# A change to a kernel

A Trainium2 kernel in raw Bass for eight cores. Each change is traced through the code before it is run; then its result is given, and at the end why.

## The inputs

From the reference program:

~~~python
D_MODEL = 2048
BATCH = 4
SEQ = 2048
DEPTH = 1
CHUNK = 64
HG_HEADS = 8
HG_DK = 128
HG_DV = 128
HG_WIDTH = HG_HEADS * HG_DV
AT_HEADS = 16
AT_DH = 64
AT_WIDTH = AT_HEADS * AT_DH
LEFT_CHUNKS = 8
BAND = (LEFT_CHUNKS + 1) * CHUNK
REL_CLIP = 256
N_REL = 2 * REL_CLIP + 1
D_FF = 4 * D_MODEL
N_BRANCH = 2
EPS = 1e-6
D_IN = 4 * HG_WIDTH + 3 * AT_WIDTH + N_BRANCH * D_MODEL
SPLIT_POINTS = (HG_WIDTH, 2 * HG_WIDTH, 3 * HG_WIDTH, 4 * HG_WIDTH,
                4 * HG_WIDTH + AT_WIDTH, 4 * HG_WIDTH + 2 * AT_WIDTH, 4 * HG_WIDTH + 3 * AT_WIDTH)
def setup_inputs(seed: int = 0) -> dict:
    key = jax.random.key(seed)
    ks = jax.random.split(key, 13)
    f32 = jnp.float32
    x = jax.random.normal(ks[0], (BATCH, SEQ, D_MODEL), f32)
    w_in = jax.random.normal(ks[1], (DEPTH, D_MODEL, D_IN), f32) * D_MODEL ** -0.5
    lb_logits = jax.random.normal(ks[2], (DEPTH + 1, HG_WIDTH), f32)
    hg_norm_w = 1.0 + 0.02 * jax.random.normal(ks[3], (DEPTH, HG_DV), f32)
    rel_bias = 0.1 * jax.random.normal(ks[4], (DEPTH, AT_HEADS, N_REL), f32)
    w_branch_a = jax.random.normal(ks[5], (DEPTH, HG_WIDTH, D_MODEL), f32) * HG_WIDTH ** -0.5
    w_branch_b = jax.random.normal(ks[6], (DEPTH, AT_WIDTH, D_MODEL), f32) * AT_WIDTH ** -0.5
    w_out = jax.random.normal(ks[7], (DEPTH, D_MODEL, D_MODEL), f32) * D_MODEL ** -0.5
    norm_mix_w = 1.0 + 0.02 * jax.random.normal(ks[8], (DEPTH, D_MODEL), f32)
    norm_mlp_w = 1.0 + 0.02 * jax.random.normal(ks[9], (DEPTH, D_MODEL), f32)
    w_up = jax.random.normal(ks[10], (DEPTH, D_MODEL, D_FF), f32) * D_MODEL ** -0.5
    w_down = jax.random.normal(ks[11], (DEPTH, D_FF, D_MODEL), f32) * D_FF ** -0.5
    norm_final_w = 1.0 + 0.02 * jax.random.normal(ks[12], (D_MODEL,), f32)
    return {"x": x, "w_in": w_in, "lb_logits": lb_logits, "hg_norm_w": hg_norm_w,
            "rel_bias": rel_bias, "w_branch_a": w_branch_a, "w_branch_b": w_branch_b,
            "w_out": w_out, "norm_mix_w": norm_mix_w, "norm_mlp_w": norm_mlp_w,
            "w_up": w_up, "w_down": w_down, "norm_final_w": norm_final_w}
~~~

## The kernel

This version passes the check below. Parts that the changes do not touch are left out, as marked.

~~~python
from contextlib import ExitStack
import numpy as np
import concourse.bass as bass
import concourse.mybir as mybir
from concourse.bass_utils import run_bass_kernel_spmd
F32 = mybir.dt.float32
BF16 = mybir.dt.bfloat16
AF = mybir.ActivationFunctionType
ALU = mybir.AluOpType
NEG = -30000.0
EPS = 1e-6
QS = 128.0 ** -0.5
SC = 64.0 ** -0.5
SB_LO = 16512
SB_HI = 229344
class Lay:
    def __init__(self, nc):
        self.nc = nc
        self.off = SB_LO
    def room(self, nbytes):
        at = (self.off + 63) // 64 * 64
        self.off = at + nbytes
        assert self.off <= SB_HI, self.off
        return at
    def put(self, name, shape, dtype, at=None):
        n = int(np.prod(shape))
        size = n * (2 if dtype == BF16 else 4)
        if at is None:
            at = self.room(size)
        assert at + size <= SB_HI, (name, at, size)
        t = self.nc.alloc_sbuf_tensor_at(name, [128, n], dtype, offset=at)
        ap = t[:, :]
        if len(shape) == 2:
            ap = ap.rearrange("p (a b) -> p a b", b=shape[1])
        elif len(shape) == 3:
            ap = ap.rearrange("p (a b c) -> p a b c", b=shape[1], c=shape[2])
        return ap
def build_nc():
    nc = bass.Bass("TRN2", target_bir_lowering=False)
    def din(name, shape):
        return nc.dram_tensor(name, shape, F32, kind="ExternalInput").ap()
# ... lines 42 to 55 left out
    rbt_d = din("rbt", [128, 16, 384])
    crep_d = din("crep", [128, 16])
    hb_d = din("hbias", [128, 1])
    out_d = nc.dram_tensor("out", [1024, 2048], F32, kind="ExternalOutput").ap()
    L = Lay(nc)
# ... lines 61 to 69 left out
    lb = L.put("lb", [8], F32)
    oml = L.put("oml", [8], F32)
# ... lines 72 to 77 stand in the diff
    H_off = L.room(32768)
    uT_h0 = L.put("uT_h0", [16, 512], BF16, at=H_off)
    uT_h1 = L.put("uT_h1", [16, 512], BF16, at=H_off + 16384)
    uT_own = L.put("uT_own", [16, 1024], BF16)
    top = L.off
    V_hg = L.put("V_hg", [16, 1024], BF16, at=top)
    L.off = top + 32768
# ... lines 85 to 91 left out
    L.off = top
    hres = L.put("hres", [8, 2048], F32)
    yaT = L.put("yaT", [8, 1024], BF16, at=top + 49152)
    top3 = L.off
    ybT = L.put("ybT", [8, 1024], BF16)
    top2 = L.off
    L.off = top + 32768
# ... lines 99 to 103 left out
    L.off = top3
# ... lines 105 to 109 left out
    Sb = [L.put("Sb_%s" % c, [8, 128], BF16, at=P_off + 2048 * i) for i, c in enumerate("ab")]
    eb_off = L.off
    f_eb = [L.put("f_eb_%s" % c, [512], F32) for c in "abc"]
    h_th = [L.put("h_th_%s" % c, [512], F32, at=(eb_off + 63) // 64 * 64 + 2048 * i) for i, c in enumerate("ab")]
    tok_off = L.off
    b_tok = [L.put("b_tok_%s" % c, [4, 128], BF16) for c in "ab"]
    b_As = [L.put("b_As_%s" % c, [512], BF16) for c in "ab"]
    h_kh = [L.put("h_kh_%s" % c, [512], BF16, at=tok_off + 1024 * i) for i, c in enumerate("ab")]
    h_kt = [L.put("h_kt_%s" % c, [4, 128], BF16, at=tok_off + 2048 + 1024 * i) for i, c in enumerate("ab")]
    b_os = L.put("b_os", [512], BF16)
    S0 = L.put("S0", [8, 128], F32)
    L.off = H_off
    T_s = [L.put("T_s_%s" % c, [8, 128], F32) for c in "ab"]
    f_om = [L.put("f_om_%s" % c, [512], F32) for c in "ab"]
    f_os = L.put("f_os", [512], F32)
    f_en = L.put("f_en", [512], F32)
    assert L.off <= H_off + 16384
    L.off = top
# ... lines 128 to 141 stand in the diff
    Vext.append(L.put("Vext_b", [12, 4, 65], BF16))
    PT.append(L.put("PT_b", [2, 640], BF16))
    assert L.off <= H_off + 16384
    assert L.off <= top + 49152
    L.off = top2
# ... lines 147 to 152 stand in the diff
    hn = [L.put("hn_%s" % c, [2048], BF16) for c in "ab"]
    junk5 = L.put("junk5", [2048], BF16)
# ... lines 155 to 161 left out
    slots.append(L.put("wslot_d", [16, 512], BF16, at=H_off))
    hid = [L.put("hid_%s" % c, [4, 1024], BF16, at=H_off + 16384 + 8192 * i) for i, c in enumerate("ab")]
    wrep = L.put("wrep", [2048], F32, at=top3)
    ost = [L.put("ost_%s" % c, [2048], F32, at=H_off + 32768 + 8192 * i) for i, c in enumerate("abcd")]
    U_F, U_HG, U_AT, U_GT, U_OUT, U_MLP, NU = 2, 4, 12, 18, 34, 39, 71
    def slot_of(u):
        if u < 38:
            return u % 3
# ... lines 170 to 181 stand in the diff
        held[slot_of(u)] += 16
        w_count.append(held[slot_of(u)])
    def t_before(n):
        return 15 * (n // 2) + 8 * (n % 2)
    with ExitStack() as es:
        ps = es.enter_context(nc.psum_tensor("ps", [128, 4096], F32))
        bk = [ps[:, 512 * i:512 * (i + 1)] for i in range(8)]
        def sem(name):
            return es.enter_context(nc.semaphore(name))
        w_in_s = [sem("w_landed_%s" % c) for c in "abcd"]
        c_dma, c_pool, c_dve, c_act = sem("c_dma"), sem("c_pool"), sem("c_dve"), sem("c_act")
        x_in = [sem("x_in_%s" % c) for c in "abcd"]
        wmix_in = sem("wmix_in")
        n_ssq, n_sd, n_rstd, n_xn, n_tp, n_ea, n_ed = [sem("n_" + c) for c in ("ssq", "sd", "rstd", "xn", "tp", "ea", "ed")]
        v_p, v_a, v_d = sem("v_p"), sem("v_a"), sem("v_d")
        hp_f, hp_tr, hp_s = sem("hp_f"), sem("hp_tr"), sem("hp_s")
        ha_th, ha_kt = sem("ha_th"), sem("ha_kt")
        hd_g, hd_P, hd_k, hd_s, hd_one = sem("hd_g"), sem("hd_P"), sem("hd_k"), sem("hd_s"), sem("hd_one")
        (p_q, p_f, p_g, p_tr, p_u, p_A, p_o, p_ms) = [sem("p_" + c) for c in ("q", "f", "g", "tr", "u", "A", "o", "ms")]
        (a_th, a_sq, a_sg, a_lg, a_eb, a_en, a_tok, a_os, a_ln, a_rs) = [
# ... lines 202 to 208 stand in the diff
        g_p, ga_g, gd_a, gd_b, gd_m = sem("g_p"), sem("ga_g"), sem("gd_a"), sem("gd_b"), sem("gd_m")
        h_in = [sem("h_in_%d" % t) for t in range(8)]
        wmlp_in = sem("wmlp_in")
        o_p, o_d = sem("o_p"), sem("o_d")
        m_ssq, m_sd, m_rstd, m_hn, m_tp, m_ea, m_ed = [sem("m_" + c) for c in ("ssq", "sd", "rstd", "hn", "tp", "ea", "ed")]
        u_p, u_r, u_h, y_p, y_d = sem("u_p"), sem("u_r"), sem("u_h"), sem("y_p"), sem("y_d")
        f_w, f_sq2, f_sd2, f_rs2, f_o = sem("f_w"), sem("f_sq2"), sem("f_sd2"), sem("f_rs2"), sem("f_o")
        out_s = [sem("out_%s" % c) for c in "abcd"]
# ... lines 217 to 222 left out
        def seg_of(u, s):
            f = slots[slot_of(u)].rearrange("p k c -> p (k c)")
            return [f[:, s * 2048 + k * 128:s * 2048 + (k + 1) * 128] for k in range(16)]
        def chain(e, out, lhs, rhs, done):
            for i in range(len(lhs)):
                ins = e.matmul(out, lhsT=lhs[i], rhs=rhs[i], start=i == 0, stop=i == len(lhs) - 1)
            ins.then_inc(done, 1)
        def sync_program(e):
# ... lines 231 to 234 left out
            for dst, src in ((lbl, lbl_d), (hgw, hgw_d), (crep, crep_d), (hb, hb_d)):
                e.dma_start(out=dst, in_=src).then_inc(c_dma, 16)
            for i in range(1, 16):
# ... lines 238 to 249 stand in the diff
                e.dma_start(out=hres[:, t, :], in_=xw[1024 + t * 128:1152 + t * 128, :]).then_inc(h_in[t], 16)
            e.dma_start(out=wmlp, in_=wmlp_d).then_inc(wmlp_in, 16)
# ... lines 252 to 258 left out
        def weight_loads(e, u):
            sl, done = slots[slot_of(u)], w_in_s[slot_of(u)]
            if u < U_AT:
                w, i, n = (w_v, u, 8192) if u < U_F else (w_f, u - U_F, 8192) if u < U_HG else (w_hg, u - U_HG, 6144)
                e.dma_start(out=sl.rearrange("p k c -> p (k c)")[:, 0:n], in_=w[i, :, :]).then_inc(done, 16)
            elif u < U_GT:
                e.dma_start(out=sl.rearrange("p k c -> p (k c)"), in_=w_at[u - U_AT, :, :]).then_inc(done, 16)
            elif u < U_OUT:
                e.dma_start(out=sl.rearrange("p k c -> p (k c)")[:, 0:6144], in_=w_gate[u - U_GT, :, :]).then_inc(done, 16)
            elif u < U_MLP:
# ... lines 269 to 272 left out
        def wait_unit_used(e, u):
            if u < U_F:
                e.wait_ge(v_p, 31 + u)
            elif u < U_HG:
                e.wait_ge(hp_f, 8 * (u - U_F + 1))
# ... lines 278 to 286 stand in the diff
                e.wait_ge(u_p, 8 * ((u - U_MLP) // 2 + 1))
            else:
                e.wait_ge(y_p, 8 * ((u - U_MLP) // 2 + 1))
        def pool_program(e):
# ... lines 291 to 321 left out
            for n in range(16):
# ... lines 323 to 328 left out
                else:
                    e.wait_ge(d_T, t_before(n))
                    e.tensor_tensor(out=Sb[par][:, 0, :], in0=T_s[1 - par][:, 7, :],
                                    in1=f_eb[(n - 1) % 3][:, 511:512].broadcast_to([128, 128]), op=ALU.mult).then_inc(l_sb, 1)
                ebc = f_eb[n % 3].rearrange("p (c t) -> p c t", t=64)
                e.wait_ge(a_eb, n + 1)
                for c0, c1 in ((0, 4), (4, 7)):
                    e.wait_ge(d_T, t_before(n) + c1)
                    e.tensor_tensor(out=Sb[par][:, c0 + 1:c1 + 1, :], in0=T_s[par][:, c0:c1, :],
                                    in1=ebc[:, c0:c1, 63:64].broadcast_to([128, c1 - c0, 128]), op=ALU.mult).then_inc(l_sb, 1)
# ... lines 339 to 343 left out
                if n == 11:
                    e.memset(Vext[0][:, :, :, 64:65], 1.0).then_inc(tp_i, 1)
            pool_ya(e, 15)
            e.wait_ge(l_ya, 16)
            e.memset(Vext[1][:, :, :, 64:65], 1.0).then_inc(tp_i, 1)
# ... lines 349 to 355 stand in the diff
            for u in range(21, 38):
                wait_unit_used(e, u - 3)
# ... lines 358 to 364 left out
        def pool_ya(e, n):
            e.wait_ge(d_om, n + 1)
            e.wait_ge(a_sg, n + 1)
            e.tensor_tensor(out=yaT[:, n // 2, (n % 2) * 512:(n % 2) * 512 + 512], in0=f_om[n % 2], in1=f_sg[n % 3],
                            op=ALU.mult).then_inc(l_ya, 1)
        def pe_transpose(e, i):
            e.wait_ge(n_xn, i + 1)
            for half, drained in ((0, n_ea), (1, n_ed)):
# ... lines 373 to 375 left out
                for f in range(8):
                    g = 8 * half + f
                    ins = e.transpose(out=bt[:, f * 128:(f + 1) * 128], in_=xn[i % 2][:, g * 128:(g + 1) * 128], identity=ident_b)
                ins.then_inc(n_tp, 1)
        def tile_cols(i):
            uT, t0 = ublk(i // 4)
            return uT, slice(t0 + (i % 4) * 128, t0 + (i % 4) * 128 + 128)
        def pe_values(e, i):
            uT, ts = tile_cols(i)
# ... lines 385 to 398 left out
        def pe_hist_tr(e, m):
# ... lines 400 to 405 left out
            for j in range(4):
                ins = e.transpose(out=bt[:, j * 128:(j + 1) * 128], in_=h_kh[m % 2][:, j * 128:(j + 1) * 128], identity=ident_b)
            ins.then_inc(hp_tr, 1)
        def pe_hist_s(e, m):
# ... lines 410 to 413 left out
            for j in range(4):
                ins = e.matmul(bk[4 + h % 2][:, 0:128], lhsT=h_kt[m % 2][:, j, :], rhs=V_hg[:, 4 * b + j, h * 128:(h + 1) * 128],
# ... lines 416 to 434 left out
        def own_proj(e, n, s, b, done, part=(0, 16)):
# ... lines 436 to 449 left out
        def pe_q(e, n, part=(0, 16)):
# ... lines 451 to 462 left out
        def pe_tr_A(e, n):
# ... lines 464 to 474 left out
            for j in range(4):
                ins = e.transpose(out=bt[:, j * 128:(j + 1) * 128], in_=kT[:, j * 128:(j + 1) * 128], identity=ident_b)
            ins.then_inc(p_tr, 1)
            for j in range(4):
                cs = slice(j * 128, (j + 1) * 128)
                ins = e.matmul(bk[4][:, cs], lhsT=kT[:, cs], rhs=qT[:, cs], start=True, stop=True)
            ins.then_inc(p_A, 1)
        def pe_u(e, n):
# ... lines 483 to 486 left out
            for c in range(8 - b):
                j, rows = c // 2, slice(c % 2 * 64, c % 2 * 64 + 64)
                ins = e.matmul(bk[5 + c % 2][:, j * 128:(j + 1) * 128], lhsT=b_tok[n % 2][rows, j, :],
                               rhs=V_hg[rows, 8 + 4 * b + j, h * 128:(h + 1) * 128], start=True, stop=True)
            ins.then_inc(p_u, 1)
        def pe_o(e, n):
# ... lines 493 to 497 left out
            for j in range(4):
                e.matmul(bk[7][:, j * 128:(j + 1) * 128], lhsT=V_hg[:, 8 + 4 * b + j, h * 128:(h + 1) * 128],
                         rhs=b_As[n % 2][:, j * 128:(j + 1) * 128], start=True, stop=False)
                for c in (2 * j, 2 * j + 1):
                    ins = e.matmul(bk[7][:, c * 64:(c + 1) * 64], lhsT=Sb[n % 2][:, c, :], rhs=b_qT[n % 2][:, c * 64:(c + 1) * 64],
# ... lines 503 to 509 left out
        def pe_own(e):
# ... lines 511 to 521 left out
            for n in range(16):
                pe_tr_A(e, n)
# ... lines 524 to 603 stand in the diff
                    rows = slice(hh * 64, hh * 64 + 64)
                    out = bk[hh][:, o * 128:(o + 1) * 128] if o < 3 else bk[2 + hh][:, (o - 3) * 128:(o - 2) * 128]
                    ins = e.matmul(out, lhsT=akT[j % 2][rows, kt * 128:(kt + 1) * 128], rhs=aqT[j % 2][rows, qt * 128:(qt + 1) * 128],
                                   start=True, stop=True)
            ins.then_inc(t_s, 1)
        def pe_weighted(e, P):
            j, qt = P // 8, P % 8
# ... lines 611 to 620 stand in the diff
                                   rhs=Vext[j // 2 % 2][:, qt + 4 - o, 2 * (j % 2) + hh, :], start=o == 0, stop=o == 4)
            ins.then_inc(t_o, 1)
# ... lines 623 to 625 left out
        def pe_attn(e):
            for P in range(64):
                j, qt = P // 8, P % 8
# ... lines 629 to 663 stand in the diff
                return i % 4, U_OUT + i // 4
            return 4 + i % 4, (37, 36, 35, 38)[i // 4 - 4]
        def pe_out_group(e, i):
            t, u = out_group(i)
            sl = slots[slot_of(u)]
            if i % 4 == 0:
                e.wait_ge(w_in_s[slot_of(u)], w_count[u])
            if i >= 6:
                e.wait_ge(o_d, i - 5)
            chain(e, bk[i % 6], [mergedT[:, k, t * 128:(t + 1) * 128] for k in range(16)], [sl[:, k, :] for k in range(16)], o_p)
        def pe_hn(e, t):
# ... lines 675 to 677 left out
            for f in range(8):
                ins = e.transpose(out=bk[6].bitcast(BF16)[:, f * 128:(f + 1) * 128], in_=hn[t % 2][:, f * 128:(f + 1) * 128], identity=ident_b)
            ins.then_inc(m_tp, 1)
            if t:
                e.wait_ge(m_ed, t)
            for f in range(8):
                ins = e.transpose(out=bk[7].bitcast(BF16)[:, f * 128:(f + 1) * 128], in_=hn[t % 2][:, (8 + f) * 128:(9 + f) * 128], identity=ident_b)
# ... lines 685 to 691 left out
        def pe_up(e, fb, un):
            half, fi, i = un // 4, un % 4, 8 * fb + un
# ... lines 694 to 706 left out
        def pe_mlp(e):
# ... lines 708 to 711 left out
            for fb in range(16):
# ... lines 713 to 715 left out
                for t in range(8):
# ... lines 717 to 724 left out
                    for k in range(4):
                        for cg in range(4):
                            ins = e.matmul(bk[4 + cg], lhsT=hid[fb % 2][:, k, t * 128:(t + 1) * 128], rhs=sb[:, k, cg * 512:(cg + 1) * 512],
# ... lines 728 to 817 left out
        def act_ms(e, n):
            e.wait_ge(p_ms, n + 1)
            if n:
                e.wait_ge(d_om, n)
            e.activation(out=f_os, in_=bk[4], func=AF.Ln, bias=eps_c[:, 0:1]).then_inc(a_ln, 1)
            e.wait_ge(a_ln, n + 1)
            e.activation(out=f_os, in_=f_os, func=AF.Exp, scale=-0.5).then_inc(a_rs, 1)
        def act_own(e):
# ... lines 826 to 831 left out
            act_exps(e, 0)
            for n in range(16):
# ... lines 834 to 867 stand in the diff
            hist = [qt + 4 - o < 4 for o in range(5)]
            e.wait_ge(t_s, P + 1)
# ... lines 870 to 872 left out
            for o0, o1 in ((3, 5),) if hist[3] == hist[4] else ((3, 4), (4, 5)):
                bias = hb[:, 0:1] if hist[o0] else 0.0
                ins = e.activation(out=PT[P % 2][:, :, o0 * 128:o1 * 128], in_=far[:, :, (o0 - 3) * 128:(o1 - 3) * 128], func=AF.Exp,
                                   bias=bias, scale=SC)
            ins.then_inc(ta_f, 1)
            e.wait_ge(td_s, P + 1)
            first = hist.index(True) if True in hist[0:3] else 3
            for o0, o1 in ((0, first), (first, 3)):
                if o0 < o1:
# ... lines 882 to 905 stand in the diff
        def act_hn_out(e, t):
            e.wait_ge(m_tp, 2 * t + 1)
# ... lines 908 to 914 left out
        def scalar_program(e):
            e.wait_ge(c_dve, 1)
            e.activation(out=lbw[:, 8:16], in_=lbw[:, 0:8], func=AF.Exp, scale=-1.0).then_inc(c_act, 1)
# ... lines 918 to 945 left out
        def dve_norm(e):
# ... lines 947 to 960 left out
            for i in range(16):
                uT, ts = tile_cols(i)
# ... lines 963 to 1014 left out
        def dve_As(e, n):
# ... lines 1016 to 1018 left out
            e.tensor_tensor(out=b_As[n % 2], in0=bk[4], in1=maskA, op=ALU.mult).then_inc(d_As, 1)
        def dve_T(e, n):
            h, b, par = n // 2, n % 2, n % 2
            e.wait_ge(p_u, n + 1)
# ... lines 1023 to 1025 left out
            for c in range(8 - b):
                ub = bk[5 + c % 2][:, (c // 2) * 128:(c // 2 + 1) * 128]
                if c == 0 and b == 0:
                    e.wait_ge(hd_s, h + 1)
                    e.tensor_tensor(out=T_s[par][:, 0, :], in0=S0[:, h, :], in1=ub, op=ALU.subtract).then_inc(d_T, 1)
# ... lines 1031 to 1033 left out
                e.wait_ge(d_T, t_before(n) + c)
                e.scalar_tensor_tensor(out=T_s[par][:, c, :], in0=prev, scalar=eb, in1=ub, op0=ALU.mult, op1=ALU.subtract).then_inc(d_T, 1)
        def dve_om(e, n):
# ... lines 1037 to 1043 stand in the diff
            dve_scan(e, 0)
            dve_hist_s(e, 7)
            dve_kq(e, 0)
            for n in range(16):
                if n + 1 < 16:
                    dve_g(e, n + 1)
                dve_As(e, n)
# ... lines 1051 to 1080 stand in the diff
                e.wait_ge(t_t, P - 1)
            y = bk[4 + P % 2][:, 0:130].rearrange("p (h c) -> p h c", c=65)
            rc = rcp[:, 2 * (P % 2):2 * (P % 2) + 2].rearrange("p (h c) -> p h c", c=1)
            e.reciprocal(rc, y[:, :, 64:65]).then_inc(td_r, 1)
            e.wait_ge(td_r, P + 1)
            e.tensor_tensor(out=ybt[P % 2].rearrange("p (h c) -> p h c", c=64), in0=y[:, :, 0:64], in1=rc.broadcast_to([128, 2, 64]),
# ... lines 1087 to 1097 stand in the diff
                if qt == 0:
                    e.wait_ge(td_b, 2 * (j + 1))
# ... lines 1100 to 1109 stand in the diff
                    dve_bias(e, j + 1)
            dve_weighted(e, 63)
# ... lines 1112 to 1124 stand in the diff
                                op=ALU.add).then_inc(gd_m, 1)
        def dve_down(e, i):
# ... lines 1127 to 1130 left out
            e.tensor_tensor(out=hres[:, t, :], in0=hres[:, t, :], in1=ps[:, 2048:4096], op=ALU.add).then_inc(y_d, 1)
        def dve_square(e, i):
            fb, un = i // 8, i % 8
            half, fi = un // 4, un % 4
# ... lines 1135 to 1137 left out
            elif i == 0:
                e.wait_ge(o_p, 32)
            e.tensor_tensor(out=hid[fb % 2][:, fi, half * 512:(half + 1) * 512], in0=rr[i % 2], in1=rr[i % 2], op=ALU.mult).then_inc(u_h, 1)
# ... lines 1141 to 1163 left out
        def dve_final(e, t):
# ... lines 1165 to 1169 left out
            e.scalar_tensor_tensor(out=ost[t % 4], in0=hres[:, t, :], scalar=rstd7[:, t:t + 1], in1=wrep, op0=ALU.mult,
                                   op1=ALU.mult).then_inc(f_o, 1)
        def vector_program(e):
            e.wait_ge(c_dma, 64)
            e.tensor_tensor(out=lbw[:, 0:8], in0=lbl[:, 8:16], in1=lbl[:, 0:8], op=ALU.subtract).then_inc(c_dve, 1)
            e.wait_ge(c_act, 2)
            e.tensor_scalar(out=lbw, in0=lbw, scalar1=1.0, scalar2=None, op0=ALU.add).then_inc(c_dve, 1)
            e.wait_ge(c_dve, 2)
            e.reciprocal(lb, lbw[:, 0:8]).then_inc(c_dve, 1)
            e.reciprocal(oml, lbw[:, 8:16]).then_inc(c_dve, 1)
            e.wait_ge(c_dve, 4)
# ... lines 1181 to 1188 stand in the diff
            e.wait_ge(ta_p, 64)
            dve_gates(e)
# ... lines 1191 to 1237 left out
def _host_prep(inputs):
# ... lines 1239 to 1241 left out
    hgw = np.ascontiguousarray(np.asarray(inputs["hg_norm_w"], np.float32)[0].reshape(128, 1))
# ... lines 1243 to 1249 left out
    rbt = rb[:, idx]
    invalid = np.broadcast_to((o == 0) & (k >= 64) & (t < 64), idx.shape)
    rbt = np.where(invalid[None], np.float32(NEG), rbt)
    rbt = np.ascontiguousarray(rbt.transpose(1, 0, 2, 3).reshape(128, 16, 384)).astype(np.float32)
    crep = np.ascontiguousarray(np.broadcast_to(rb[:, 512][None, :], (128, 16))).astype(np.float32)
# ... lines 1255 to 1258 left out
        return w.reshape(kt, 128, nb, cols).transpose(2, 1, 0, 3)
    w_hg = np.concatenate([tiles(w_in[:, c:c + 1024], 128) for c in (0, 1024, 3072)], axis=2)
    w_qk = np.concatenate([tiles(w_in[:, c:c + 1024], 128) for c in (4096, 5120)], axis=2).reshape(8, 128, 4096)
    w_av = tiles(w_in[:, 6144:7168], 256).reshape(4, 128, 4096)
    w_at = np.stack([np.concatenate(two, axis=1) for two in (
        (w_qk[0], w_av[0]), (w_qk[1], w_av[1]), (w_qk[2], w_qk[3]), (w_av[2], w_qk[4]), (w_qk[5], w_av[3]), (w_qk[6], w_qk[7]))])
    w_gate = np.concatenate([tiles(w_in[:, 7168:9216], 128), tiles(w_in[:, 9216:11264], 128),
                             tiles(inputs["w_branch_a"][0], 128), tiles(inputs["w_branch_b"][0], 128)], axis=2)
    w_down = np.asarray(inputs["w_down"], np.float32)[0].reshape(16, 4, 128, 2048).transpose(0, 2, 1, 3)
    shared = {
        "w_v": np.ascontiguousarray(tiles(w_in[:, 2048:3072], 512).reshape(2, 128, 8192)),
# ... lines 1270 to 1275 left out
        "lbl": lbl, "hgw": hgw, "wmix": wmix, "wmlp": wmlp, "wfin": wfin, "rbt": rbt, "crep": crep,
    }
    in_maps = []
    for c in range(8):
        b, half = c // 2, c % 2
        xwin = np.zeros((2048, 2048), np.float32)
        if half == 1:
# ... lines 1283 to 1291 left out
def kernel(**inputs):
# ... lines 1293 to 1298 left out
    for c in range(8):
        b, half = c // 2, c % 2
        out[b, half * 1024:(half + 1) * 1024] = res.results[c]["out"]
    return out
~~~

## The check

Each version is built for the chip and then run in the instruction-level simulator with its race detector on. The run must end, and the outputs must be finite and agree with the reference within bounds. A version can fail by a data race, a semaphore race, a deadlock, NaN or inf, wrong values, a read of memory that it has not written, or a refusal by the build. The simulator fills memory that was never written with NaN and refuses most reads of bytes that still belong to an earlier tile.

## Change 1, to the kernel above

~~~diff
--- before.py
+++ after.py
@@ -72,6 +72,7 @@
     hom = L.put("hom", [8], F32)
     lbm = L.put("lbm", [8], F32)
     hgw = L.put("hgw_s", [1], F32)
+    hgwh = L.put("hgwh", [1], F32)
     crep = L.put("crep_s", [16], F32)
     hb = L.put("hb", [1], F32)
     slots = [L.put("wslot_%s" % c, [16, 512], BF16) for c in "abc"]
@@ -128,14 +129,15 @@
     aqT = [L.put("aqT_a", [1024], BF16)]
     akT = [L.put("akT_a", [1536], BF16)]
     Vext = [L.put("Vext_a", [12, 4, 65], BF16)]
-    PT = [L.put("PT_a", [2, 640], BF16)]
+    rbt = [L.put("rbt_a", [2, 384], F32)]
     assert L.off <= top + 16384
     L.off = top + 16384
-    rbt = L.put("rbt_s", [16, 384], F32)
+    PT = [L.put("PT_a", [2, 640], BF16)]
+    rbt += [L.put("rbt_%s" % c, [2, 384], F32) for c in "bc"]
     tmpS = [L.put("tmpS_%s" % c, [2, 384], F32) for c in "ab"]
     ybt = [L.put("ybt_%s" % c, [128], BF16) for c in "ab"]
     rcp = L.put("rcp", [4], F32)
-    assert L.off <= top + 49152
+    assert L.off <= top + 32768
     L.off = H_off
     aqT.append(L.put("aqT_b", [1024], BF16))
     akT.append(L.put("akT_b", [1536], BF16))
@@ -147,6 +149,8 @@
     mergedT = L.put("mergedT", [16, 1024], BF16, at=H_off)
     g_a = [L.put("g_a_%s" % c, [512], F32) for c in "ab"]
     g_b = [L.put("g_b_%s" % c, [512], F32) for c in "ab"]
+    g_a.append(L.put("g_a_c", [512], F32, at=top + 32768))
+    g_b.append(L.put("g_b_c", [512], F32, at=top + 32768 + 2048))
     L.off = top3
     u2T = uT_own
     wmlp = L.put("wmlp_s", [2048], F32)
@@ -170,12 +174,24 @@
         if u == 38:
             return 1
         return (0, 2, 3, 1)[(u - U_MLP) % 4]
-    QK_AT = ((0, 0), (1, 0), (2, 0), (2, 1), (3, 1), (4, 0), (5, 0), (5, 1))
-    V_AT = ((0, 1), (1, 1), (3, 0), (4, 1))
-    def chain_no(j, c):
-        return c if j < 0 else 11 + 8 * j + c
-    def drained_by_act(g):
-        return (g + 1) // 2 if g <= 11 else 6 + (g - 11 + 1) // 2
+    QK_AT = ((0, 0), (1, 0), (1, 1), (2, 1), (3, 0), (4, 0), (4, 1), (5, 1))
+    V_AT = ((0, 1), (2, 0), (3, 1), (5, 0))
+    def at_chain(g):
+        if g < 6:
+            return (("p", 0, 0), ("p", 0, 2), ("p", 0, 3), ("v", 0, 0), ("v", 0, 1), ("v", 0, 2))[g]
+        j, c = (g - 6) // 8, (g - 6) % 8
+        if j % 2 == 0:
+            return (("v", j // 2, 3), ("p", j, 1), ("p", j, 4), ("v", j // 2, 4), ("p", j + 1, 0), ("v", j // 2, 5),
+                    ("p", j + 1, 2), ("p", j + 1, 3))[c]
+        return (("p", j, 1), ("p", j, 4), ("p", j + 1, 0), ("p", j + 1, 2), ("p", j + 1, 3), ("v", j // 2 + 1, 0),
+                ("v", j // 2 + 1, 1), ("v", j // 2 + 1, 2))[c]
+    N_AT = 64
+    def g_buf(i):
+        return 2 if i == 2 else i % 2
+    def g_count(i, part):
+        if i >= 3:
+            return 4 * i + part + 1
+        return 2 * i + part + 1 if part < 2 else 6 + 2 * i + part - 1
     w_count = []
     held = [0, 0, 0, 0]
     for u in range(NU):
@@ -202,7 +218,7 @@
             sem("a_" + c) for c in ("th", "sq", "sg", "lg", "eb", "en", "tok", "os", "ln", "rs")]
         (d_g, d_bb, d_kT, d_qT, d_As, d_T, d_om) = [sem("d_" + c) for c in ("g", "bb", "kT", "qT", "As", "T", "om")]
         l_sb, l_ya = sem("l_sb"), sem("l_ya")
-        rbt_in = sem("rbt_in")
+        rbt_in = [sem("rbt_in_%s" % c) for c in "abc"]
         t_c, t_s, t_o, t_t = [sem("t_" + c) for c in ("c", "s", "o", "t")]
         ta_c, ta_f, ta_p, td_c, td_s, td_r, td_y, td_t, tp_z, tp_i, td_b = [
             sem("t" + c) for c in ("a_c", "a_f", "a_p", "d_c", "d_s", "d_r", "d_y", "d_t", "p_z", "p_i", "d_b")]
@@ -238,12 +254,19 @@
                 if i >= 4:
                     e.wait_ge(n_xn, i - 3)
                 x_tile(i)
-            e.wait_ge(p_o, 16)
-            e.wait_ge(p_u, 16)
-            e.wait_ge(l_ya, 16)
-            e.dma_start(out=rbt, in_=rbt_d).then_inc(rbt_in, 16)
+            for j in range(8):
+                if j == 0:
+                    e.wait_ge(hp_s, 16)
+                elif j == 1:
+                    e.wait_ge(p_o, 16)
+                    e.wait_ge(p_u, 16)
+                elif j >= 3:
+                    e.wait_ge(td_s, 8 * (j - 2))
+                e.dma_start(out=rbt[j % 3], in_=rbt_d[:, 2 * j:2 * j + 2, :]).then_inc(rbt_in[j % 3], 16)
             e.wait_ge(td_t, 64)
-            for t in range(6):
+            for t in (0, 1, 2, 3, 5, 4):
+                if t == 4:
+                    e.wait_ge(gd_m, 3)
                 e.dma_start(out=hres[:, t, :], in_=xw[1024 + t * 128:1152 + t * 128, :]).then_inc(h_in[t], 16)
             e.wait_ge(g_p, 128)
             for t in range(6, 8):
@@ -278,9 +301,9 @@
             elif u < U_AT:
                 e.wait_ge(p_g, 2 * (u - U_HG + 1))
             elif u < U_GT:
-                e.wait_ge(t_c, (11, 27, 32, 43, 59, 64)[u - U_AT])
+                e.wait_ge(t_c, (12, 25, 32, 44, 57, 64)[u - U_AT])
             elif u < U_OUT:
-                e.wait_ge(g_p, 8 * (u - U_GT + 1))
+                e.wait_ge(g_p, 8 * (u - U_GT + 1) if u > U_GT else 10)
             elif u < U_MLP:
                 e.wait_ge(o_p, {34: 4, 35: 28, 36: 24, 37: 20, 38: 32}[u])
             elif (u - U_MLP) % 2 == 0:
@@ -349,7 +372,7 @@
             for P in range(64):
                 e.wait_ge(ta_p, P + 1)
                 e.memset(PT[P % 2][0:64, :, 576:640], 0.0).then_inc(tp_z, 1)
-                for at, u in ((2, 15), (18, 16), (24, 17), (34, 18), (50, 19), (56, 20)):
+                for at, u in ((6, 15), (19, 16), (26, 17), (38, 18), (51, 19), (58, 20)):
                     if P == at:
                         wait_unit_used(e, u - 3)
                         weight_loads(e, u)
@@ -524,80 +547,66 @@
                 if n + 2 < 16:
                     pe_f(e, n + 2)
                 else:
-                    pe_at_chain(e, -1, 3 * (n - 14))
+                    pe_at_chain(e, 3 * (n - 14))
                 if n:
                     pe_o(e, n - 1)
                 pe_u(e, n)
                 if n + 2 < 16:
                     pe_q(e, n + 2, (0, 8))
                 else:
-                    pe_at_chain(e, -1, 3 * (n - 14) + 1)
+                    pe_at_chain(e, 3 * (n - 14) + 1)
                 if n:
                     pe_ms(e, n - 1)
                 if n + 2 < 16:
                     pe_q(e, n + 2, (8, 16))
                     pe_g(e, n + 2)
                 else:
-                    pe_at_chain(e, -1, 3 * (n - 14) + 2)
-            pe_at_chain(e, -1, 6)
+                    pe_at_chain(e, 3 * (n - 14) + 2)
             pe_o(e, 15)
-            pe_at_chain(e, -1, 7)
+            pe_at_chain(e, 6)
             pe_ms(e, 15)
-            for c in range(8, 11):
-                pe_at_chain(e, -1, c)
-        def at_bank(j, c):
-            return bk[c % 3] if j < 0 and c < 8 else bk[6 + chain_no(j, c) % 2]
+        def at_bank(g):
+            return bk[g % 3] if g < 6 else bk[6 + g % 2]
         def wait_at_drained(e, g):
-            if drained_by_act(g + 1) > drained_by_act(g):
-                e.wait_ge(ta_c, drained_by_act(g + 1))
-            else:
-                e.wait_ge(td_c, g + 1 - drained_by_act(g + 1))
-        def pe_at_chain(e, j, c):
-            g = chain_no(j, c)
-            if j < 0 and c < 3:
-                e.wait_ge((a_th, a_sq, a_sg)[c], 16)
-            elif j < 0 and c < 8:
+            e.wait_ge(td_c if g % 2 else ta_c, g // 2 + 1)
+        def pe_at_chain(e, g):
+            if g < 3:
+                e.wait_ge((a_th, a_sq, a_sg)[g], 16)
+            elif g < 6:
                 wait_at_drained(e, g - 3)
-            elif j < 0 and c == 8:
+            elif g == 6:
                 e.wait_ge(d_T, t_before(16))
-            elif j < 0 and c == 9:
+            elif g == 7:
                 e.wait_ge(d_om, 16)
             else:
                 wait_at_drained(e, g - 2)
-            if c < 5:
-                p = j + 1
-                i, half = QK_AT[p]
-                if c == 0 and half == 0:
-                    e.wait_ge(w_in_s[slot_of(U_AT + i)], w_count[U_AT + i])
-                f = slots[slot_of(U_AT + i)].rearrange("p k c -> p (k c)")
+            if g in (0, 10, 19, 32, 42, 51):
+                u = U_AT + (0, 10, 19, 32, 42, 51).index(g)
+                e.wait_ge(w_in_s[slot_of(u)], w_count[u])
+            kind, n, c = at_chain(g)
+            i, half = (QK_AT if kind == "p" else V_AT)[n]
+            f = slots[slot_of(U_AT + i)].rearrange("p k c -> p (k c)")
+            if kind == "p":
                 w0 = half * 4096 + (0 if c < 2 else 2048)
                 uT, t0 = ublk(2 + c if c < 2 else c - 1)
-                chain(e, at_bank(j, c), [f[:, w0 + k * 128:w0 + (k + 1) * 128] for k in range(16)],
+                chain(e, at_bank(g), [f[:, w0 + k * 128:w0 + (k + 1) * 128] for k in range(16)],
                       [uT[:, k, t0:t0 + 512] for k in range(16)], t_c)
             else:
-                quarter, two = (0, c - 5) if j < 0 else (j // 2 + 1, 3 * (j % 2) + c - 5)
-                i, half = V_AT[quarter]
-                if (j, c) == (2, 5):
-                    e.wait_ge(w_in_s[slot_of(U_AT + i)], w_count[U_AT + i])
-                f = slots[slot_of(U_AT + i)].rearrange("p k c -> p (k c)")
-                for w in (2 * two, 2 * two + 1):
-                    uT, ts = tile_cols(4 + w)
-                    out = at_bank(j, c)[:, (w % 2) * 256:(w % 2) * 256 + 256]
+                for w in range(2):
+                    uT, ts = tile_cols(4 + 2 * c + w)
                     for k in range(16):
-                        ins = e.matmul(out, lhsT=uT[:, k, ts], rhs=f[:, half * 4096 + k * 256:half * 4096 + (k + 1) * 256],
-                                       start=k == 0, stop=k == 15)
+                        ins = e.matmul(at_bank(g)[:, w * 256:w * 256 + 256], lhsT=uT[:, k, ts],
+                                       rhs=f[:, half * 4096 + k * 256:half * 4096 + (k + 1) * 256], start=k == 0, stop=k == 15)
                 ins.then_inc(t_c, 1)
         def pe_scores(e, P):
             j, qt = P // 8, P % 8
             if P:
                 e.wait_ge(td_s, P)
                 e.wait_ge(ta_f, P)
-            else:
-                e.wait_ge(ta_c, 4)
-                e.wait_ge(td_c, 4)
-            if P and qt == 0:
-                wait_at_drained(e, chain_no(j - 1, 3))
-                wait_at_drained(e, chain_no(j - 1, 4))
+            if qt in (0, 4):
+                last = 8 * j + (0 if j % 2 else 2) if qt == 0 else 8 * j + (7 if j % 2 else 8)
+                wait_at_drained(e, max(last, 5))
+                wait_at_drained(e, max(last, 5) - 1)
             for o in range(5):
                 kt = qt + 4 - o
                 for hh in range(2):
@@ -611,10 +620,13 @@
             e.wait_ge(tp_z, P + 1)
             if P >= 2:
                 e.wait_ge(td_t, P - 1)
-            if j % 2 == 0 and qt == 0:
-                wait_at_drained(e, chain_no(j - 1, 7 if j else 10))
-                wait_at_drained(e, chain_no(j - 1, 6 if j else 9))
+            else:
+                e.wait_ge(a_ln, 16)
                 e.wait_ge(tp_i, 2)
+            if j % 2 == 0 and qt in (0, 2, 4, 6):
+                last = {0: 8 * j + 5, 2: 8 * j + 6, 4: 8 * j + 9, 6: 8 * j + 11}[qt]
+                wait_at_drained(e, last)
+                wait_at_drained(e, last - 1)
             for hh in range(2):
                 for o in range(5):
                     ins = e.matmul(bk[4 + P % 2][:, hh * 65:hh * 65 + 65], lhsT=PT[P % 2][:, hh, o * 128:(o + 1) * 128],
@@ -629,35 +641,38 @@
                 pe_scores(e, P)
                 if P:
                     pe_weighted(e, P - 1)
-                if j < 6 or (j == 6 and qt < 5):
-                    pe_at_chain(e, j, qt)
-                elif j == 7 and qt in (1, 4):
-                    pe_gate(e, 0, (qt - 1) // 3)
+                if P + 7 < N_AT:
+                    pe_at_chain(e, P + 7)
+                elif P < 63:
+                    pe_gate(e, (P - 57) // 2, (P - 57) % 2)
                 if P:
                     pe_at_tr(e, P - 1)
             pe_weighted(e, 63)
             pe_at_tr(e, 63)
         def pe_gate(e, i, part):
             m, ts = i // 2, slice((i % 2) * 512, (i % 2) * 512 + 512)
-            b = 4 * (1 - i % 2) + (part + 2) % 4
+            b = 6 + part if i < 3 and part < 2 else 4 * (i % 2) + part
             sl = slots[slot_of(U_GT + m)].rearrange("p k c -> p (k c)")[:, 0:6144].rearrange("p (k c) -> p k c", c=128)
             if i % 2 == 0 and part == 0:
                 e.wait_ge(w_in_s[slot_of(U_GT + m)], w_count[U_GT + m])
-            if i >= 2:
-                if part < 2:
+            if part < 2:
+                if i == 0:
+                    wait_at_drained(e, 62 + part)
+                elif i < 3:
+                    e.wait_ge(ga_g, 2 * (i - 1) + part + 1)
+                elif i >= 5:
                     e.wait_ge(ga_g, 2 * (i - 2) + part + 1)
-                else:
-                    e.wait_ge(gd_a if part == 2 else gd_b, i - 1)
-            elif i == 0 and part < 2:
-                wait_at_drained(e, 62 + part)
+            elif i == 1:
+                e.wait_ge(ga_g, 3 + part)
+            elif i >= 2:
+                e.wait_ge(gd_a if part == 2 else gd_b, i - 1)
             k0, n, src = ((0, 16, uT_own), (16, 16, uT_own), (32, 8, yaT), (40, 8, ybT))[part]
             chain(e, bk[b], [sl[:, k0 + k, :] for k in range(n)], [src[:, k, ts] for k in range(n)], g_p)
         def pe_gates(e):
             e.wait_ge(l_ya, 16)
+            e.wait_ge(td_t, 64)
             for i in range(32):
-                for part in range(2 if i == 0 else 0, 4):
-                    if i == 0 and part == 2:
-                        e.wait_ge(td_t, 64)
+                for part in range(2 if i < 3 else 0, 4):
                     pe_gate(e, i, part)
         def out_group(i):
             if i < 16:
@@ -834,34 +849,31 @@
                 if n + 1 < 16:
                     act_th(e, n + 1)
                 else:
-                    act_at_drain(e, -1, 0)
+                    act_at_drain(e, 0)
                 act_tok(e, n)
                 if n + 1 < 16:
                     act_silu_q(e, n + 1)
                     act_silu_g(e, n + 1)
                     act_ln(e, n + 1)
                 else:
-                    act_at_drain(e, -1, 2)
+                    act_at_drain(e, 2)
                 if n:
                     act_square(e, n - 1)
                 if n + 1 < 16:
                     act_exps(e, n + 1)
                 if n:
                     act_ms(e, n - 1)
-            act_at_drain(e, -1, 4)
-            act_at_drain(e, -1, 6)
+            act_at_drain(e, 4)
             act_square(e, 15)
             act_ms(e, 15)
-        def at_drain_to(j, c):
-            if c < 5:
-                p = j + 1
-                return (aqT[p % 2][:, c * 512:(c + 1) * 512] if c < 2 else akT[p % 2][:, (c - 2) * 512:(c - 1) * 512]), at_bank(j, c)
-            quarter, two = (0, c - 5) if j < 0 else (j // 2 + 1, 3 * (j % 2) + c - 5)
-            return (Vext[quarter % 2][:, 2 * two:2 * two + 2, :, 0:64],
-                    at_bank(j, c).rearrange("p (a b d) -> p a b d", b=4, d=64))
-        def act_at_drain(e, j, c):
-            dst, src = at_drain_to(j, c)
-            e.wait_ge(t_c, chain_no(j, c) + 1)
+        def at_drain_to(g):
+            kind, n, c = at_chain(g)
+            if kind == "p":
+                return (aqT[n % 2][:, c * 512:(c + 1) * 512] if c < 2 else akT[n % 2][:, (c - 2) * 512:(c - 1) * 512]), at_bank(g)
+            return Vext[n % 2][:, 2 * c:2 * c + 2, :, 0:64], at_bank(g).rearrange("p (a b d) -> p a b d", b=4, d=64)
+        def act_at_drain(e, g):
+            dst, src = at_drain_to(g)
+            e.wait_ge(t_c, g + 1)
             e.activation(out=dst, in_=src, func=AF.Copy).then_inc(ta_c, 1)
         def act_probs(e, P):
             j, qt = P // 8, P % 8
@@ -882,24 +894,25 @@
                     bias = hb[:, 0:1] if hist[o0] else 0.0
                     ins = e.activation(out=PT[P % 2][:, :, o0 * 128:o1 * 128], in_=tmpS[P % 2][:, :, o0 * 128:o1 * 128], func=AF.Exp, bias=bias)
             ins.then_inc(ta_p, 1)
+        def act_gate(e, i, part):
+            b = 6 + part if i < 3 else 4 * (i % 2) + part
+            e.wait_ge(g_p, g_count(i, part))
+            e.activation(out=(g_b if part else g_a)[g_buf(i)], in_=bk[b], func=AF.Tanh, scale=0.5).then_inc(ga_g, 1)
         def act_attn(e):
-            e.wait_ge(l_ya, 16)
-            act_at_drain(e, -1, 8)
-            act_at_drain(e, -1, 10)
             for P in range(64):
-                j, qt = P // 8, P % 8
+                if P == 1:
+                    e.wait_ge(l_ya, 16)
                 act_probs(e, P)
-                if qt % 2 == 1 and (j < 6 or (j == 6 and qt <= 5)):
-                    act_at_drain(e, j, qt - 1)
+                if P + 6 < N_AT:
+                    if P % 2 == 0:
+                        act_at_drain(e, P + 6)
+                elif P >= 58:
+                    act_gate(e, (P - 58) // 2, (P - 58) % 2)
         def act_gates(e):
-            for i in range(32):
-                b = 4 * (1 - i % 2)
-                if i >= 2:
-                    e.wait_ge(gd_m, i - 1)
-                e.wait_ge(g_p, 4 * i + 1)
-                e.activation(out=g_a[i % 2], in_=bk[b + 2], func=AF.Sigmoid).then_inc(ga_g, 1)
-                e.wait_ge(g_p, 4 * i + 2)
-                e.activation(out=g_b[i % 2], in_=bk[b + 3], func=AF.Sigmoid).then_inc(ga_g, 1)
+            for i in range(3, 32):
+                e.wait_ge(gd_m, i - 1)
+                act_gate(e, i, 0)
+                act_gate(e, i, 1)
         def act_hn(e, t):
             e.wait_ge(o_d, 13 + t if t < 4 else 25 + t)
             act_norm_row(e, t, hres[:, t, :], junk5, ssq5, sd5, m_ssq, m_sd)
@@ -1037,7 +1050,7 @@
             e.wait_ge(a_rs, n + 1)
             if n >= 2:
                 e.wait_ge(l_ya, n - 1)
-            e.scalar_tensor_tensor(out=f_om[n % 2], in0=bk[7], scalar=hgw[:, 0:1], in1=f_os, op0=ALU.mult, op1=ALU.mult).then_inc(d_om, 1)
+            e.scalar_tensor_tensor(out=f_om[n % 2], in0=bk[7], scalar=hgwh[:, 0:1], in1=f_os, op0=ALU.mult, op1=ALU.mult).then_inc(d_om, 1)
         def dve_own(e):
             dve_hist_s(e, 6)
             dve_g(e, 0)
@@ -1051,30 +1064,31 @@
                 if n + 1 < 16:
                     dve_scan(e, n + 1)
                 else:
-                    dve_at_drain(e, -1, 1)
+                    dve_at_drain(e, 1)
                 dve_T(e, n)
                 if n + 1 < 16:
                     dve_kq(e, n + 1)
                 if n:
                     dve_om(e, n - 1)
-            dve_at_drain(e, -1, 3)
-            dve_at_drain(e, -1, 5)
-            dve_at_drain(e, -1, 7)
+            dve_at_drain(e, 3)
+            dve_at_drain(e, 5)
             dve_om(e, 15)
-        def dve_at_drain(e, j, c):
-            dst, src = at_drain_to(j, c)
-            e.wait_ge(t_c, chain_no(j, c) + 1)
+        def dve_at_drain(e, g):
+            dst, src = at_drain_to(g)
+            e.wait_ge(t_c, g + 1)
             e.tensor_copy(dst, src).then_inc(td_c, 1)
         def dve_scores(e, P):
             e.wait_ge(t_s, P + 1)
             if P >= 2:
                 e.wait_ge(ta_p, P - 1)
             near = ps[:, 0:1024].rearrange("p (h x) -> p h x", x=512)[:, :, 0:384]
-            e.scalar_tensor_tensor(out=tmpS[P % 2], in0=near, scalar=SC, in1=rbt[:, 2 * (P // 8):2 * (P // 8) + 2, :], op0=ALU.mult,
+            e.scalar_tensor_tensor(out=tmpS[P % 2], in0=near, scalar=SC, in1=rbt[P // 8 % 3], op0=ALU.mult,
                                    op1=ALU.add).then_inc(td_s, 1)
         def dve_bias(e, j):
-            for hd in (2 * j, 2 * j + 1):
-                e.tensor_scalar(out=rbt[:, hd, :], in0=rbt[:, hd, :], scalar1=crep[:, hd:hd + 1], scalar2=None, op0=ALU.subtract).then_inc(td_b, 1)
+            e.wait_ge(rbt_in[j % 3], 16 * (j // 3 + 1))
+            for hh in range(2):
+                e.tensor_scalar(out=rbt[j % 3][:, hh, :], in0=rbt[j % 3][:, hh, :], scalar1=crep[:, 2 * j + hh:2 * j + hh + 1], scalar2=None,
+                                op0=ALU.subtract).then_inc(td_b, 1)
         def dve_weighted(e, P):
             e.wait_ge(t_o, P + 1)
             if P >= 2:
@@ -1087,11 +1101,9 @@
                             op=ALU.mult).then_inc(td_y, 1)
         def dve_at_tr(e, P):
             e.wait_ge(t_t, P + 1)
-            e.tensor_copy(ybT[:, P // 8, (P % 8) * 128:(P % 8 + 1) * 128], bk[4 + P % 2].bitcast(BF16)[:, 512:640]).then_inc(td_t, 1)
+            e.tensor_scalar(out=ybT[:, P // 8, (P % 8) * 128:(P % 8 + 1) * 128], in0=bk[4 + P % 2].bitcast(BF16)[:, 512:640], scalar1=0.5,
+                            scalar2=None, op0=ALU.mult).then_inc(td_t, 1)
         def dve_attn(e):
-            e.wait_ge(l_ya, 16)
-            dve_at_drain(e, -1, 9)
-            e.wait_ge(rbt_in, 16)
             dve_bias(e, 0)
             for P in range(64):
                 j, qt = P // 8, P % 8
@@ -1100,10 +1112,10 @@
                 dve_scores(e, P)
                 if P:
                     dve_weighted(e, P - 1)
-                if qt and qt % 2 == 0 and (j < 6 or (j == 6 and qt <= 4)):
-                    dve_at_drain(e, j, qt - 1)
-                elif j and qt == 0 and j <= 6:
-                    dve_at_drain(e, j - 1, 7)
+                if P == 1:
+                    e.wait_ge(l_ya, 16)
+                if P % 2 == 1 and P + 6 < N_AT:
+                    dve_at_drain(e, P + 6)
                 if P:
                     dve_at_tr(e, P - 1)
                 if qt == 5 and j < 7:
@@ -1112,13 +1124,13 @@
             dve_at_tr(e, 63)
         def dve_gates(e):
             for i in range(32):
-                b, u = 4 * (1 - i % 2), i % 2
+                b, u = 4 * (i % 2) + 2, g_buf(i)
                 e.wait_ge(ga_g, 2 * i + 1)
-                e.wait_ge(g_p, 4 * i + 3)
-                e.tensor_tensor(out=g_a[u], in0=g_a[u], in1=bk[b], op=ALU.mult).then_inc(gd_a, 1)
+                e.wait_ge(g_p, g_count(i, 2))
+                e.scalar_tensor_tensor(out=g_a[u], in0=g_a[u], scalar=1.0, in1=bk[b], op0=ALU.add, op1=ALU.mult).then_inc(gd_a, 1)
                 e.wait_ge(ga_g, 2 * i + 2)
-                e.wait_ge(g_p, 4 * i + 4)
-                e.tensor_tensor(out=g_b[u], in0=g_b[u], in1=bk[b + 1], op=ALU.mult).then_inc(gd_b, 1)
+                e.wait_ge(g_p, g_count(i, 3))
+                e.scalar_tensor_tensor(out=g_b[u], in0=g_b[u], scalar=1.0, in1=bk[b + 1], op0=ALU.add, op1=ALU.mult).then_inc(gd_b, 1)
                 e.wait_ge(gd_a, i + 1)
                 e.wait_ge(gd_b, i + 1)
                 e.tensor_tensor(out=mergedT[:, i // 2, (i % 2) * 512:(i % 2) * 512 + 512], in0=g_a[u], in1=g_b[u],
@@ -1181,8 +1193,9 @@
             e.tensor_scalar(out=hom, in0=oml, scalar1=0.5, scalar2=None, op0=ALU.mult).then_inc(c_dve, 1)
             e.wait_ge(c_dve, 5)
             e.tensor_tensor(out=lbm, in0=lb, in1=hom, op=ALU.add).then_inc(c_dve, 1)
+            e.tensor_scalar(out=hgwh, in0=hgw, scalar1=0.5, scalar2=None, op0=ALU.mult).then_inc(c_dve, 1)
             dve_norm(e)
-            e.wait_ge(c_dve, 6)
+            e.wait_ge(c_dve, 7)
             dve_hist(e)
             dve_own(e)
             dve_attn(e)
~~~

### Trace

1. Hunks in order.
- Layout: new `hgwh`; `rbt` becomes three [2, 384] F32 buffers; `PT_a` moves to `top + 16384`; `g_a_c` and `g_b_c` land at `top + 32768` and `top + 32768 + 2048`.
- Tables: `QK_AT`, `V_AT`, `at_chain`, `g_buf` and `g_count` replace the old chain numbering.
- Semaphores: `rbt_in` becomes three.
- Sync: eight `rbt` DMAs, and a new order for `hres` loads.
- Unit-use counts on `t_c` and `g_p`; Pool load points.
- PE: chain order, drain waits in `pe_scores` and `pe_weighted`, gate banks, six early gate chains.
- ACT: even drains, `Tanh` gates. DVE: odd drains, halved `ybT`, halved `hgw`, `(tanh + 1)` gates, per-j `dve_bias`.

2. Space. From `top`: aqT_a 2048, akT_a 3072, Vext_a 6240, which gives 11360, rounded to 11392, then rbt_a 3072 gives 14464, within 16384. From `top + 16384`: 2560 + 2·3072 + 2·3072 + 512 + 16 = 15376, within the new bound. Both asserts hold.

3. Are the early `rbt` DMAs safe? rbt_a lies over V_hg tiles 0 to 7, which the printed history matmuls read, and `e.wait_ge(hp_s, 16)` closes that. rbt_b and rbt_c lie over the own V tiles, closed by `p_o` and `p_u` at 16. For j = 3, buffer 0 was read by P = 0..7, closed by `td_s` 8. Landing counts `16 * (j // 3 + 1)` are correct, one semaphore per buffer.

4. `g_a_c` and `g_b_c` sit inside `hres[:, 4, :]`. That load waits `gd_m` 3, which is gate i = 2, the only user of buffer 2. The ACT writes at P = 62 and 63 follow `l_ya` 16. Closed.

5. Chain list by hand: g0 p(0,0), g1 p(0,2), g2 p(0,3), g3..5 v(0,0..2), g6 v(0,3), g7 p(0,1), g8 p(0,4), g9 v(0,4), g10 p(1,0), g11 v(0,5), g12 p(1,2), g13 p(1,3), g14 p(1,1), g15 p(1,4), g16 p(2,0), g17 p(2,2), g18 p(2,3), g19..21 v(1,0..2). Under `QK_AT` and `V_AT`, the first uses of units are g = 0, 10, 19, 32, 42, 51, as in the wait. Last uses are g11, 24, 31, 43, 56, 63, giving the counts 12, 25, 32, 44, 57, 64. These agree.

6. Does unit content agree with the new tables? The host line, which the diff leaves alone, stacks `(w_qk[0], w_av[0]), (w_qk[1], w_av[1]), (w_qk[2], w_qk[3]), (w_av[2], w_qk[4]), (w_qk[5], w_av[3]), (w_qk[6], w_qk[7])`. The new `QK_AT[2]` is (1, 1), which holds w_av[1], not w_qk[2]; `V_AT[1]` is (2, 0), which holds w_qk[2]; `QK_AT[4]` is (3, 0), which holds w_av[2]; `V_AT[3]` is (5, 0), which holds w_qk[6]. Head pairs from 2 on therefore get wrong projections. The numbers stay finite and are wrong at the end of the run.

7. Drain waits of `pe_scores`. For qt = 0 the reads need p(j,0), p(j,2), p(j,3): kt runs 0 to 4, and kt = 4 is columns 512..639, part of c = 3. For j = 0 `max(2, 5)` covers g2. For j = 2, last = 18 is g18, right. For j = 1, `8 * j + (0 if j % 2 else 2)` gives last = 8, yet p(1,3) is g13. The wait covers drains 8 and 7 only.

8. Does another wait order drain 13 before scores(8)? Drain 13 is odd, so DVE does it, at P = 7 (`P + 6`). DVE order at P = 7: scores(7) raising `td_s` to 8, weighted(6) raising `td_y` to 7, drain 13 raising `td_c` to 7, then at_tr(6).
PE before scores(8): chain 14 at P = 7 takes `wait_at_drained(e, 12)`, an ACT count. weighted(6) waits `td_t` at 5, and its V waits at qt = 6 are drains 11 and 10. pe_at_tr(6) has its waits in omitted lines. Then `td_s` 8 and `ta_f` 8.
`td_s` 8 precedes drain 13 on DVE. `ta_f` 8 comes from act_probs(7), where the printed waits involve `t_s`. The first printed wait that reaches g13 is chain 15 at P = 8, issued after scores(8).

9. So the DVE write of `akT[1][:, 512:1024]` and the PE read of `akT[1][:, 512:640]` at o = 0 of P = 8 have nothing printed between them. Nothing but timing (chain 14 is long) would put the write first. The same occurs at j = 3 (needs 29, waits 24), j = 5 and j = 7. The engines are independent streams joined only by semaphores, as the Trainium skill's architecture page says.

10. The qt = 4 waits: j = 0 last 8 is p(0,4); j = 1 last 15 is p(1,4). Right. V waits for j = 2: 21, 22, 25, 27 are v(1,2), v(1,3), v(1,4), v(1,5). Right.

11. Hang check. scores(4) needs drain 8: chain at P = 1, ACT at P = 2. weighted(6), issued at P = 7, needs drain 11: chain at P = 4, DVE at P = 5. Unit 15 loads at P = 6 after `t_c` 12 (chain 11, P = 4) and is needed at g32, P = 25. Unit 20 loads at P = 58 after chain 63, P = 56. No cycle appears.

12. Early banks. pe_weighted(0) uses bk4 and waits `a_ln` 16, after the ACT read of ms(15). bk5 is freed by `d_T` 120, taken at chain 6. Chain 7 uses bk7 after `d_om` 16. ACT writes PT_b, over f_om and f_os, only after `l_ya` 16 at P = 1. These close.

13. Gates. PE order is six early chains, then i = 0 parts 2 and 3 as 7 and 8, i = 1 as 9 and 10; `g_count` and the 10 for unit 18 agree. bk6 for (1, 2) waits `ga_g` 5, the read of (2, 0). i = 3 uses bk4 and bk5 after `td_t` 64. Tanh(x/2) + 1 is twice the sigmoid, and halved ya and ybT restore it.

14. Weighing: two faults stand. The missing drain wait at P = 8 leaves a write and a read of akT_b unordered, which the race detector should meet in mid-run, since order is what it checks. The stale host stacking of `w_at` gives wrong values, seen only at the final comparison. The forecast is a data race first, with wrong values behind it.

Verdict before the run: it fails with a data race (chance of passing: 2 in 100).

### Result

The version failed with a data race.

~~~text
RaceCondition: Single-core race (core 0)
READ(akT_b_131) without proper synchronization with prior op WRITE(akT_b_131) which is DVE instruction #383, but this READ is only synchronized with DVE instructions through #382.
Prior Instruction I-15742 : DVE TensorCopy out=[dt.bfloat16@akT_b_131_set+512:[[1536, 128], [1, 512]]] in=[dt.float32@ps_set+3584:[[4096, 128], [1, 512]]]  update:S[td_c]++1
Current Instruction I-3609 :  PE Matmult out=[dt.float32@ps_set:[[4096, 128], [1, 128]]] in=[dt.bfloat16@aqT_b_130_set:[[1024, 64], [1, 128]], dt.bfloat16@akT_b_131_set+512:[[1536, 64], [1, 128]]] start_tensor_calc=True stop_tensor_calc=True tile_size=(64, 128) tile_position=(0, 0) 
~~~

## Trying a fix

Steps 7 to 9 found this: the DVE TensorCopy from `ps` column 3584 (bk[7]) is drain 13; the Matmult is scores(8), o = 0. Odd j needs `8 * j + 5`. Step 6's stale `w_at` stacking is mended too.

~~~diff
--- before.py
+++ after.py
@@ -605,5 +605,5 @@
                 e.wait_ge(ta_f, P)
             if qt in (0, 4):
-                last = 8 * j + (0 if j % 2 else 2) if qt == 0 else 8 * j + (7 if j % 2 else 8)
+                last = 8 * j + (5 if j % 2 else 2) if qt == 0 else 8 * j + (7 if j % 2 else 8)
                 wait_at_drained(e, max(last, 5))
                 wait_at_drained(e, max(last, 5) - 1)
@@ -1275,5 +1275,5 @@
     w_av = tiles(w_in[:, 6144:7168], 256).reshape(4, 128, 4096)
     w_at = np.stack([np.concatenate(two, axis=1) for two in (
-        (w_qk[0], w_av[0]), (w_qk[1], w_av[1]), (w_qk[2], w_qk[3]), (w_av[2], w_qk[4]), (w_qk[5], w_av[3]), (w_qk[6], w_qk[7]))])
+        (w_qk[0], w_av[0]), (w_qk[1], w_qk[2]), (w_av[1], w_qk[3]), (w_qk[4], w_av[2]), (w_qk[5], w_qk[6]), (w_av[3], w_qk[7]))])
     w_gate = np.concatenate([tiles(w_in[:, 7168:9216], 128), tiles(w_in[:, 9216:11264], 128),
                              tiles(inputs["w_branch_a"][0], 128), tiles(inputs["w_branch_b"][0], 128)], axis=2)
~~~

For odd j, p(j, 0), p(j, 2) and p(j, 3) are chains 8j + 2, 8j + 4 and 8j + 5. The two waits cover both drain engines. Chain 8j + 5 is issued at P = 8j - 2 and drained at P = 8j - 1, so no cycle arises. The new stacking matches every entry of `QK_AT` and `V_AT` without changing a size. Left-out users of the moved buffers remain the main risk, and it is modest. Chance of passing: 87 in 100.

The patched version passed the check.

The run confirms that the two hunks together pass the check; the patched version was not run on a chip. It proves neither hunk alone, and no run showed the wrong values of the old stacking. The first hunk cures the race: PE now waits for the drain that writes its operand, in every odd group. It gives up the possible overlap of that drain with the scores, which was never sound, and no part of the change. The printed lines show no further place to mend.

## Why change 1 failed

The deciding rule is that a consumer must be ordered after the last drain among its operands, on each engine that drains, by its own wait or by one that its engine took earlier. It rests on the code and on the overview page's statement that engines synchronize only through semaphores.

Before the change, `wait_at_drained(e, chain_no(j - 1, 3))` and the same wait with 4 named the last two chains of projection j, one drained by each engine, for odd and even j alike.

The second fault has its own rule: `w_at` must be stacked in the places that `QK_AT` and `V_AT` name. The old stacking matched the old tables.

On a chip nothing printed forbids the stale read, though the long chain 14 likely hides it; not run.

The trace in hindsight. Steps 7 to 9 decided it. The message also settles that the left-out lines of `pe_at_tr` add no order that reaches drain 13. Step 9's further places, j = 3, 5 and 7, follow from the same formula but were not reported; the patched version mends them with the same constant. Step 3 is false in one place: by step 2's offsets `rbt_a` lies over history tiles 5 to 7 of `V_hg` only, and the same `hp_s` wait closes that.

To carry over. When a change renumbers a shared chain of projections, recompute each consumer's wait from the highest chain number its operands need, for odd and even groups separately, and check host packing against the new unit tables.
